# A change to a kernel

A Trainium2 kernel in raw Bass. Each change is traced through the code before it is run; then its result is given, and at the end why.

## The inputs

From the reference program:

~~~python
D_MODEL = 1024
BATCH = 1
SEQ = 1024
DEPTH = 1
DEC_BATCH = 8
DEC_SEQ = 16
PAST_LEN = 512
CHUNK = 64
SB_HEADS = 8
SB_HEAD_DIM = 64
SB_WIDTH = SB_HEADS * SB_HEAD_DIM
SB_Q_BLOCK = 128
HG_HEADS = 4
HG_KEY_DIM = 128
HG_VAL_DIM = 128
HG_KEY_WIDTH = HG_HEADS * HG_KEY_DIM
HG_VAL_WIDTH = HG_HEADS * HG_VAL_DIM
HG_BLOCK = 16
NORM_EPS = 1e-6
IN_SIZES = (SB_WIDTH, SB_WIDTH, SB_WIDTH, SB_WIDTH,
            HG_KEY_WIDTH, HG_KEY_WIDTH, HG_VAL_WIDTH, HG_VAL_WIDTH,
            D_MODEL, D_MODEL)
IN_WIDTH = sum(IN_SIZES)
kernel_name = 'stickbreak_hgrn2_streaming_step'
_drawn_inputs = setup_inputs
def setup_inputs(seed: int = 0) -> dict:
    key = jax.random.key(seed)
    ks = jax.random.split(key, 16)
    f32 = jnp.float32
    nrm = lambda k, shape: jax.random.normal(k, shape, f32)
    return {
        'x_prompt': nrm(ks[0], (BATCH, SEQ, D_MODEL)),
        'x_sample': nrm(ks[1], (DEC_BATCH, DEC_SEQ, D_MODEL)),
        'cache_sb_k': nrm(ks[2], (DEPTH, DEC_BATCH, PAST_LEN, SB_HEADS, SB_HEAD_DIM)),
        'cache_sb_v': nrm(ks[3], (DEPTH, DEC_BATCH, PAST_LEN, SB_HEADS, SB_HEAD_DIM)),
        'state_hgrn': 0.5 * nrm(ks[4], (DEPTH, DEC_BATCH, HG_HEADS, HG_KEY_DIM, HG_VAL_DIM)),
        'g_pre': 1.0 + 0.02 * nrm(ks[5], (DEPTH, D_MODEL)),
        'w_in': nrm(ks[6], (DEPTH, D_MODEL, IN_WIDTH)) * D_MODEL ** -0.5,
        'b_gate': 0.02 * nrm(ks[7], (DEPTH, 2 * D_MODEL)),
        'hg_lb_raw': 0.1 * nrm(ks[8], (DEPTH + 1, HG_KEY_WIDTH)),
        'hg_norm_g': 1.0 + 0.02 * nrm(ks[9], (DEPTH, HG_HEADS, HG_VAL_DIM)),
        'w_branch_a': nrm(ks[10], (DEPTH, SB_WIDTH, D_MODEL)) * SB_WIDTH ** -0.5,
        'w_branch_b': nrm(ks[11], (DEPTH, HG_VAL_WIDTH, D_MODEL)) * HG_VAL_WIDTH ** -0.5,
        'w_out': nrm(ks[12], (DEPTH, D_MODEL, D_MODEL)) * D_MODEL ** -0.5,
        'g_post': 1.0 + 0.02 * nrm(ks[13], (DEPTH, D_MODEL)),
    }
def setup_inputs(seed=0):
    import zlib
    import numpy as np
    out = dict(_drawn_inputs(seed))
    spreads = {}
    factors = {}
    for name, (base, spread) in spreads.items():
        noise = np.random.default_rng([zlib.crc32(name.encode()), seed]).standard_normal(out[name].shape)
        drawn = base * np.exp(spread * noise) if base else spread * noise
        out[name] = jnp.asarray(drawn.astype(out[name].dtype))
    for name, factor in factors.items():
        out[name] = (out[name] * factor).astype(out[name].dtype)
    return out
~~~

## The kernel

This version passes the check below. Parts that the changes do not touch are left out, as marked.

~~~python
from contextlib import ExitStack
import numpy as np
import concourse.bass as bass
from concourse import mybir
F32 = mybir.dt.float32
F32R = mybir.dt.float32r
ALU = mybir.AluOpType
ACT = mybir.ActivationFunctionType
P = 128
D = 1024
SEQ, STREAMS, DSEQ, PAST = 1024, 8, 16, 512
TOK = SEQ + STREAMS * DSEQ
WIN = 384
NW = TOK // WIN
KT_N = D // P
PAIRS = 4
DH = 64
QW = 512
# ... lines 19 to 23 left out
NBLK = SEQ // BLK
NT = TOK // P
NCH = SEQ // P
HB = NCH * 2 * BLK
F_END, F_HK, F_HQ, F_K, F_Q, F_ALL, F_START, F_W = 0, 40, 72, 104, 120, 136, 144, 160
# ... lines 29 to 39 left out
STEPS = attention_steps()
assert len(STEPS) == NS
def diagonal(n):
    wd, j, _ = STEPS[n]
    return j >= 4 * wd
def first_col(n):
    wd, j, _ = STEPS[n]
# ... lines 47 to 80 left out
GATE_B_SLOT = (8, 7, 6, 8, 7, 8, 7, 8)
def slot_user_before(dm, kind):
    slot = dm if kind == 0 else GATE_B_SLOT[dm]
# ... lines 84 to 90 left out
    return max(i for i, (c, _) in enumerate(PROLOGUE) if c == g) + 1
# ... lines 92 to 100 left out
def tile_rank(n):
    wd, j, _ = STEPS[n]
# ... lines 103 to 108 left out
SW = PAST + P
# ... lines 110 to 114 left out
def build(nc, xT, wch, ckT, cv, st, c1, c2, yT, okT, ov, osp, oss, spill):
    with ExitStack() as ctx:
# ... lines 117 to 124 left out
        def take(name, shape, dt=F32):
            o = off[0]
            off[0] += 4 * int(np.prod(shape[1:]))
            off[0] += (-off[0]) % 32
            return at(name, shape, dt, o), o
        def over(offset):
            o = [offset]
            def place(name, shape, dt=F32):
                t = at(name, shape, dt, o[0])
                o[0] += 4 * int(np.prod(shape[1:]))
                return t
            return place
        def sem(name):
            return ctx.enter_context(nc.semaphore(name))
        xh, _ = take("xh", [P, KT_N, TOK], F32R)
        xl, _ = take("xl", [P, KT_N, TOK], F32R)
# ... lines 141 to 147 left out
        k1, _ = take("k1", [P, C1_W])
        lbv, _ = take("lbv", [P, 5, 4])
        ngate, _ = take("ngate", [P, 16])
# ... lines 151 to 159 left out
        qT, kT, zA, v_nat, hq, kb, lf, i_nat, zB = stage
# ... lines 161 to 163 left out
        HIGH = {2: at("wh_2", wide, F32R, home["hq"]), 3: at("wh_3", wide, F32R, home["kb"]), 4: at("wh_4", wide, F32R, home["i_nat"])}
# ... lines 165 to 167 left out
        KT_, kt_o = take("KTc", [P, STREAMS, PAST])
        V_, v_o = take("Vc", [P, STREAMS, 4, P])
        KS = [at(f"KS{h}", [P, SEQ], F32R, v_o + 4 * SEQ * h) for h in range(2)]
        QS = [at(f"QS{h}", [P, SEQ], F32R, v_o + 4 * SEQ * (2 + h)) for h in range(2)]
        k2, _ = take("k2", [P, C2_W])
        qbd, _ = take("qbd", [P, STREAMS, 2, DSEQ])
        kTs, _ = take("kTs", [P, P])
        vs, _ = take("vs", [P, P])
        zAs, _ = take("zAs", [P, P])
        tmpT = [take(f"tmpT{i}", [P, WIN])[0] for i in range(2)]
        ones_x, zero_x = kTs, hq
        negtri_r, _ = take("negtri_r", [P, P], F32R)
        rows_r, _ = take("rows_r", [P, P], F32R)
        bm, _ = take("bm", [P, NBLK + STREAMS])
        be, _ = take("be", [P, NBLK + STREAMS])
        fac, _ = take("fac", [P, F_W])
# ... lines 184 to 189 stand in the diff
        SPL = [take(f"SPL{i}", [P, QW], F32R)[0] for i in range(2)]
        RT = [take(f"RT{h}", [P, QW], F32R)[0] for h in range(2)]
        zr = [take(f"zr{i}", [P, QW])[0] for i in range(4)]
        aw_o = off[0] + 4 * QW
        Aw = [take(f"Aw{i}", [P, QW])[0] for i in range(3)]
        place = over(bt_o)
        Es = place("Es", [P, 2, SW])
        CUs = place("CUs", [P, 2, SW])
        As = place("As", [P, 5, 256])
        EK = place("EK", [P, TOK])
        EQ = place("EQ", [P, TOK])
        Os = place("Os", [P, 256])
        place = over(bt_o)
        KB = place("KB", [P, HB + 2 * BLK])
        QB = place("QB", [P, HB])
# ... lines 205 to 213 stand in the diff
        QA = place("QA", [P, SEQ])
# ... lines 215 to 224 stand in the diff
        hsq = place("hsq", [P, 4 * P])
        hrs = place("hrs", [P, 4 * P])
        OC, HSQ, HRS = (oc, oc, oc_s), (hsq, hsq, hsq_s), (hrs, hrs, hrs_s)
        place = over(kt_o)
        xw = [place(f"xw{w}", [P, KT_N, WIN]) for w in range(2)]
        xsq = [place(f"xsq{i}", [P, 2, WIN]) for i in range(2)]
        place = over(bt_o)
# ... lines 232 to 235 left out
        place = over(work)
        gh = place("gh", [P, KT_N, TOK], F32R)
        graw = place("graw", [P, KT_N, TOK])
        gl = at("gl", [P, KT_N, TOK], F32R, work + 4 * KT_N * TOK)
        place = over(work)
        yb = place("yb", [P, KT_N, TOK])
        ysq, ysa, yrs = ([place(f"{name}{w}", [P, WIN]) for w in range(NW)] for name in ("ysq", "ysa", "yrs"))
        no4 = place("no4", [P, P])
        bank = [ctx.enter_context(nc.psum_tensor(f"bank{i}", [P, 512], F32)) for i in range(8)]
        CH, Z, OB, TB, XB = bank[0:2], bank[2:5], bank[5], bank[6], bank[7]
# ... lines 246 to 252 left out
        negtri, negones, causal, hgmask, hgmask_s, smask, reset, reset_s, rows4, rows8 = (
# ... lines 254 to 328 left out
        s_ge = sem("block_decay_log")
        s_EX = sem("decay_exp")
        s_hqd = sem("queries_decayed")
        s_hki = sem("keys_grown")
# ... lines 333 to 343 stand in the diff
        s_KV = sem("block_updates")
        s_ch = sem("state_step")
        s_h3 = sem("hgrn_out")
        s_oc = sem("hgrn_out_copied")
# ... lines 348 to 354 left out
        s_ss = sem("sample_state")
# ... lines 356 to 378 left out
        def need(eng, s, v):
            if v > 0:
                eng.wait_ge(s, v)
# ... lines 382 to 411 left out
        def _(sp):
# ... lines 413 to 416 left out
            def load_x(w, half):
                rows = 4 if w else 2
# ... lines 419 to 492 left out
        def _(pe):
            def product(g, w, q, n=None):
# ... lines 495 to 500 left out
                for m in range(8 * q, 8 * q + 8):
# ... lines 502 to 506 left out
                    rows = xl if part == 1 else xh
# ... lines 508 to 533 left out
            def first_pair(w):
                cols, pair = slice(w * WIN, (w + 1) * WIN), [(4 * w + i, PROLOGUE[4 * w + i][0]) for i in range(2)]
                for n, c in pair:
# ... lines 537 to 539 left out
                    for k in range(KT_N):
                        if k % 2 == 0:
                            pe.wait_ge(s_xhi, 4 * w + k // 2 + 1)
                        nc.tensor.matmul(CH[n % 2][:, 0:WIN], high_of(c)[:, k, :], xh[:, k, cols], start=(k == 0), stop=False,
                                         skip_group_check=True)
                        nc.tensor.matmul(CH[n % 2][:, 0:WIN], low_of(c)[:, k, :], xh[:, k, cols], start=False, stop=False,
                                         skip_group_check=True)
# ... lines 547 to 575 left out
            for p in range(PAIRS):
                need(pe, s_ch, NCH * p)
                need(pe, s_atm, NT * p)
                need(pe, s_ss, 2 * p)
                late = []
                for n in range(B_STEPS):
                    if n < NS:
                        wd, j, h = STEPS[n]
                        c0, t = first_col(n), NS * p + n
                        if n == 0:
                            pe.wait_ge(s_qkh, 6 * (p + 1))
# ... lines 587 to 593 stand in the diff
                            need(pe, s_S, SUMS * p + sums_until(n - 4))
                        c0 = row_col(n)
                        keys, queries = slice(j * P, (j + 1) * P), slice(wd * QW + c0, (wd + 1) * QW)
                        nc.tensor.matmul(ZB[n % 4][:, c0:QW], KS[h][:, keys], QS[h][:, queries], start=True, stop=False)
                        nc.tensor.matmul(ZB[n % 4][:, c0:QW], KS[h][:, keys], QL[h][:, queries],
# ... lines 599 to 602 left out
                    if 2 <= n <= NS + 1:
# ... lines 604 to 606 left out
                        def add(weights, rows, lo):
                            return nc.tensor.matmul(ZB[m % 4][:, lo:QW], weights, rows[:, lo:QW], start=False, stop=True,
                                                    skip_group_check=True)
                        if q == 0:
                            pe.wait_ge(s_cr, 3)
                            pe.wait_ge(s_sp, t + 1)
                            i = add(negtri, E[m % 2], c0)
# ... lines 614 to 623 left out
                    if n >= 4 and n % 2 == 0:
                        wd, j, _ = STEPS[n - 4]
# ... lines 626 to 634 left out
                        for h in range(2):
                            r = slice(DH * h, DH * h + DH)
                            nc.tensor.matmul(OB[r, c0:QW], v_nat[:, j * P + DH * h:j * P + DH * h + DH],
                                             Aw[(n - 4 + h) % 3][:, c0:QW], start=(j == 4 * wd + 3), stop=(j == 0),
                                             skip_group_check=True).then_inc(s_av, 1)
# ... lines 640 to 644 left out
                for m in range(A_STEPS):
# ... lines 646 to 667 left out
                    if m == 2:
                        pe.wait_ge(s_gA, 2 * (p + 1))
                        pe.wait_ge(s_ate, p + 1)
                        for g in range(2):
                            nc.tensor.matmul(OB[:, P * g:P * g + P], As[:, 4, P * g:P * g + P], vs[:, :], start=(g == 0), stop=True,
                                             skip_group_check=True)
                        pe.wait_ge(s_kv[1], 16 * (p + 1))
                        for j in (3, 2, 1, 0):
                            for n in range(STREAMS):
                                g, r = divmod(n, 4)
                                i = nc.tensor.matmul(OB[32 * r:32 * r + 32, P * g:P * g + P], As[:, j, 32 * n:32 * n + 32],
                                                     V_[:, n, j, :], start=False, stop=True, skip_group_check=True)
# ... lines 680 to 685 left out
                    if m >= 3:
                        c = m - 3
                        pieces, mid = A_PIECES[m], len(A_PIECES[m]) // 2
                        before, between, after = {7: (pieces[:mid], [], pieces[mid:]), NT: ([], pieces, [])}.get(
                            c, ([], pieces[:mid], pieces[mid:]))
                        for x in before:
                            product(8 + 8 * p + x // 9, x // 3 % 3, x % 3)
# ... lines 693 to 699 stand in the diff
                            nc.tensor.transpose(XB[:, 0:P], KA[:, cols] if c < NCH else lf[:, cols], ident).then_inc(s_kt, 1)
                            pe.wait_ge(s_hqd, p + 1)
                            pe.wait_ge(s_hki, p + 1)
                            need(pe, s_atm, NT * p + c)
                            need(pe, s_ato, NCH * p + c)
                            i = nc.tensor.matmul(Z[2][:, 0:P], kb[:, cols], hq[:, cols], start=True, stop=True)
                            if c < NCH:
                                h0 = 2 * BLK * c
                                nc.tensor.matmul(Z[2][:, P:P + 64], lf[:, cols], Q1[:, h0:h0 + 64], start=True, stop=True)
                                i = nc.tensor.matmul(Z[2][:, P + 64:2 * P], KB[:, h0:h0 + P], QB[:, h0:h0 + 64],
# ... lines 710 to 713 left out
                        if 1 <= c <= NT:
                            b = c - 1
                            pe.wait_ge(s_kn, NT * p + b + 1)
                            if b < NCH:
                                if b == 0:
                                    pe.wait_ge(s_te, 6 * (p + 1))
                                if b >= 2:
                                    pe.wait_ge(s_ch, NCH * p + b - 1)
                                mm = nc.tensor.matmul(Z[b % 2][:, 0:P], kn[b % 2][:, :], i_nat[:, b * P:(b + 1) * P],
# ... lines 723 to 737 stand in the diff
                        if 2 <= c <= NT + 1:
                            b = c - 2
                            if b == 0:
                                pe.wait_ge(s_gs, 2 * (p + 1))
                            if b in (4, 8):
                                pe.wait_ge(s_oc, 3 * p + b // 4)
                            pe.wait_ge(s_atm, NT * p + b + 1)
                            o0 = P * (b % 4)
                            if b < NCH:
                                pe.wait_ge(s_ato, NCH * p + b + 1)
                            i = nc.tensor.matmul(OB[:, o0:o0 + P], i_nat[:, b * P:(b + 1) * P], attm[b % 3][:, :],
                                                 start=True, stop=True)
                            if 0 < b < NCH:
                                pe.wait_ge(s_ch, NCH * p + b)
                                i = nc.tensor.matmul(OB[:, o0:o0 + P], St[b % 4][:, :], QA[:, b * P:(b + 1) * P],
                                                     start=False, stop=True, skip_group_check=True)
                            elif b == NCH:
                                pe.wait_ge(s_S0m, p + 1)
                                for s in range(STREAMS):
                                    i = nc.tensor.matmul(OB[:, o0 + DSEQ * s:o0 + DSEQ * s + DSEQ], S0s[:, s, :],
                                                         hq[:, SEQ + DSEQ * s:SEQ + DSEQ * s + DSEQ], start=False, stop=True,
                                                         skip_group_check=True)
                            i.then_inc(s_h3, 1)
                        if c in MS_STEP:
                            g = MS_STEP.index(c)
# ... lines 763 to 770 stand in the diff
                    else:
                        for x in A_PIECES[m]:
                            product(8 + 8 * p + x // 9, x // 3 % 3, x % 3)
                    if p + 1 < PAIRS:
                        for w12 in late:
# ... lines 776 to 780 left out
            for g in range(GATE_G0 + 4, OUT_G0):
# ... lines 782 to 791 left out
                for w in range(NW):
# ... lines 793 to 795 left out
                    for half, bk in ((0, UA[n % 2]), (1, UB[n % 2])):
                        for m in range(12):
# ... lines 798 to 802 left out
                            rows = gl if part == 1 else gh
# ... lines 804 to 806 left out
            def y_square_sum(w, last):
                if last:
                    pe.wait_ge(s_yq, 20 + 2 * w)
                    nc.tensor.matmul(Z[w][:, 0:WIN], no4[:, :], ysq[w][:, :], start=False, stop=True).then_inc(s_yn, 1)
# ... lines 811 to 827 left out
        def _(act):
# ... lines 829 to 833 left out
            def tmp_free(idx):
# ... lines 835 to 840 left out
                half, r = divmod(r, 6)
# ... lines 842 to 1004 left out
            for p in range(PAIRS):
                recurrence_over(act, p - 1, norm=False)
                late = []
                for n in range(B_STEPS):
# ... lines 1009 to 1029 left out
                    if n < NS and tile_rank(n) > 0:
                        c0, t = first_col(n), NS * p + n
                        act.wait_ge(s_sp, t + 1)
                        nc.scalar.activation(SPH[n % 2][:, c0:QW], E[n % 2][:, c0:QW], ACT.Copy).then_inc(s_sph, 1)
                    if 2 <= n <= NS + 1 and STEPS[n - 2][1] > 0:
# ... lines 1035 to 1037 left out
                        nc.scalar.activation(RT[STEPS[m][2]][0:1, cols], zr[m % 4][0:1, cols], ACT.Copy).then_inc(s_Sh, 1)
# ... lines 1039 to 1051 left out
                for m in range(A_STEPS):
# ... lines 1053 to 1075 left out
                    if m == 1:
                        for g in range(2):
                            act.wait_ge(s_ast, 3 * p + g + 1)
                            nc.scalar.activation(As[:, 0:4, P * g:P * g + P], Z[g][:, :].rearrange("s (j c) -> s j c", j=4), ACT.Copy)
                        act.wait_ge(s_ast, 3 * p + 3)
                        nc.scalar.activation(As[:, 4, :], Z[2][:, 0:256], ACT.Copy).then_inc(s_ate, 1)
                    if m >= 3:
                        c = m - 3
# ... lines 1084 to 1090 stand in the diff
                                nc.scalar.activation(a[0:32, 32:64], z[0:32, P:P + 32], ACT.Copy)
                                nc.scalar.activation(a[64:96, 96:128], z[64:96, P + 32:P + 64], ACT.Copy)
                                nc.scalar.activation(a[0:64, 64:128], z[0:64, P + 64:2 * P], ACT.Copy).then_inc(s_ato, 1)
                        for g in range(3):
                            if c == MS_STEP[g]:
# ... lines 1096 to 1098 left out
                                nc.scalar.activation(HRS[g][:, 0:n], XB[:, 0:n], ACT.Ln, scale=-1.0 / P, bias=eps_col).then_inc(s_hl, 1)
                                act.wait_ge(s_hl, 3 * p + g + 1)
                                nc.scalar.activation(HRS[g][:, 0:n], HRS[g][:, 0:n], ACT.Exp, scale=-0.5).then_inc(s_hr, 1)
                        if c in OUT_STEP:
                            g = OUT_STEP.index(c)
                            n = P * (GROUPS[g][1] - GROUPS[g][0])
                            act.wait_ge(s_h3, NT * p + GROUPS[g][1])
                            need(act, s_hg, 3 * p + min(g, 1))
                            nc.scalar.activation(OC[g][:, 0:n], OB[:, 0:n], ACT.Copy).then_inc(s_oc, 1)
# ... lines 1108 to 1114 left out
            for kind in range(2):
                for w in range(NW):
                    window_gate(2, kind, w)
                    for t in RELOADS[3 * kind + w]:
                        if t == 0:
                            recurrence_over(act, PAIRS - 1)
                            act.wait_ge(s_h3, NT * PAIRS)
# ... lines 1122 to 1129 left out
            for dm, w in MERGED:
                cols = slice(w * WIN, (w + 1) * WIN)
                act.wait_ge(s_mg, 3 * dm + w + 1)
                nc.scalar.activation(xh[:, dm, cols], slots[dm][:, cols], ACT.Copy).then_inc(s_mh, 1)
            def y_rstd(w):
                act.wait_ge(s_yn, w + 1)
                nc.scalar.activation(yrs[w][:, :], Z[w][:, 0:WIN], ACT.Ln, scale=-1.0 / D, bias=eps_col).then_inc(s_yl, 1)
# ... lines 1137 to 1151 left out
        def _(dve):
            V = nc.vector
            def split_weights(g):
# ... lines 1155 to 1159 left out
                V.tensor_tensor(low_of(g)[:, :, :], raw_of(g)[:, :, :], high_of(g)[:, :, :].bitcast(F32),
                                ALU.subtract).then_inc(s_wlo, 1)
# ... lines 1162 to 1170 left out
            def low_parts(pp, what):
                if what == 0:
                    dve.wait_ge(s_qkh, 6 * pp + 2)
                    for h in range(2):
                        own, other = slice(DH * h, DH * h + DH), slice(DH * (1 - h), DH * (1 - h) + DH)
                        V.tensor_tensor(KS[h][other, :], kT[own, 0:SEQ], KS[h][own, :].bitcast(F32), ALU.subtract).then_inc(s_qkl, 1)
# ... lines 1177 to 1180 left out
                for n, (h, dst) in enumerate(((1, 1), (1, 0), (0, 1), (0, 0))):
# ... lines 1182 to 1186 left out
                    V.tensor_tensor(QL[h][to, :], qT[own, 0:SEQ], QS[h][own, :].bitcast(F32), ALU.subtract).then_inc(s_qkl, 1)
# ... lines 1188 to 1195 left out
            def turn_recurrence(p, w12):
                c, w = divmod(w12, 3)
                if c == 2:
                    turned(6 * p + 3 + w, i_nat[:, w * WIN:(w + 1) * WIN], ((s_h3, NT * p), (s_im, p)))
            def own_weights(p, g):
                dve.wait_ge(s_as, 2 * p + g + 1)
                V.scalar_tensor_tensor(Es[:, g, PAST:SW], Es[:, g, PAST:SW], BIG, smask[:, P * g:P * g + P],
                                       ALU.min, ALU.mult).then_inc(s_asm, 1)
            def later_row(p, m):
                cols = slice(row_col(m), QW)
                row = zr[m % 4][0:1, cols]
                dve.wait_ge(s_a, NS * p + m + 1)
                V.tensor_tensor(row, ZB[m % 4][0:1, cols], row, ALU.subtract).then_inc(s_S, 1)
            def later_row_low(p, m):
                h, cols = STEPS[m][2], slice(row_col(m), QW)
# ... lines 1211 to 1222 stand in the diff
                def quarters(t, o, n):
                    return t[:, o:o + n * NCH].rearrange("c (n r) -> c n r", r=n)
                own, to_mid = pairs(be, 0), pairs(bm, 0)
                end, hk, hq_ = pairs(fac, F_END), pairs(fac, F_HK), pairs(fac, F_HQ)
                V.tensor_tensor(fac[:, F_END:F_END + NBLK + STREAMS], be[:, :], bm[:, :], ALU.subtract).then_inc(s_ge, 1)
                V.tensor_tensor(halves[:, :], own[:, :, 0], own[:, :, 1], ALU.add).then_inc(s_ge, 1)
                V.tensor_copy(hq_[:, :, 0], to_mid[:, :, 0]).then_inc(s_ge, 1)
                V.tensor_tensor(hq_[:, :, 1], own[:, :, 0], to_mid[:, :, 1], ALU.add).then_inc(s_ge, 1)
                dve.wait_ge(s_ge, 9 * p + 4)
                V.tensor_copy(hk[:, :, 1], end[:, :, 1]).then_inc(s_ge, 1)
                V.tensor_tensor(hk[:, :, 0], end[:, :, 0], own[:, :, 1], ALU.add).then_inc(s_ge, 1)
                half = quarters(halves, 0, 2)
                V.tensor_tensor(fac[:, F_ALL:F_ALL + NCH], half[:, :, 0], half[:, :, 1], ALU.add).then_inc(s_ge, 1)
                V.tensor_tensor(quarters(fac, F_Q, 2), quarters(fac, F_HQ, 4)[:, :, 2:4],
                                half[:, :, 0:1].broadcast_to([P, NCH, 2]), ALU.add).then_inc(s_ge, 1)
                dve.wait_ge(s_ge, 9 * p + 6)
                V.tensor_tensor(quarters(fac, F_K, 2), quarters(fac, F_HK, 4)[:, :, 0:2],
                                half[:, :, 1:2].broadcast_to([P, NCH, 2]), ALU.add).then_inc(s_ge, 1)
            def chunk_operands(p):
                def blocks(t, n=4):
                    return t[:, 0:n * BLK * NCH].rearrange("c (n r t) -> c n r t", r=n, t=BLK)
# ... lines 1244 to 1252 left out
                scale(lambda r: blocks(KA)[:, :, r, :], lambda r: k[:, :, r, :], F_HK, 4, 2, 4).then_inc(s_hke, 1)
# ... lines 1254 to 1258 left out
                V.tensor_tensor(lf[:, SEQ:TOK].rearrange("c (n t) -> c n t", t=DSEQ), kb[:, SEQ:TOK].rearrange("c (n t) -> c n t", t=DSEQ),
                                gg[:, NBLK:, None].broadcast_to([P, STREAMS, DSEQ]), ALU.mult).then_inc(s_hke, 1)
# ... lines 1261 to 1270 left out
                scale(lambda r: blocks(QB, 2)[:, :, r - 2, :], lambda r: q[:, :, r, :], F_HQ, 4, 2, 4).then_inc(s_hke, 1)
                scale(lambda r: blocks(QA)[:, :, r, :], lambda r: q[:, :, r, :], F_HQ, 4, 0, 2)
                scale(lambda r: blocks(QA)[:, :, r, :], lambda r: q[:, :, r, :], F_Q, 2, 2, 4).then_inc(s_hke, 1)
            def gated_low(t):
                dve.wait_ge(s_gh, t + 1)
                r = graw[:, ROW_OF[t], :]
                V.tensor_tensor(gl[:, ROW_OF[t], :], r, gh[:, ROW_OF[t], :].bitcast(F32), ALU.subtract).then_inc(s_gl, 1)
            def add_squares(w):
                for r in range(1, 4):
                    dve.wait_ge(s_xsq, 4 * w + r + 1)
                    need(dve, s_xsa, 3 * w + r - 1)
                    V.tensor_tensor(xsa[w % 2][:, :, :], xsa[w % 2][:, :, :], xsq[(3 * w + r) % 2][:, :, :], ALU.add).then_inc(s_xsa, 1)
            def normed_rows(w):
                dve.wait_ge(s_xrs, w + 1)
                for k in range(KT_N):
                    V.scalar_tensor_tensor(xw[w][:, k, :], xw[w][:, k, :], gpre[:, k:k + 1], xrs[:, 0:WIN],
                                           ALU.mult, ALU.mult).then_inc(s_xn, 1)
            def low_rows(w):
                for r in range(4):
                    dve.wait_ge(s_xhi, 4 * w + r + 1)
                    t, cols = slice(2 * r, 2 * r + 2), slice(w * WIN, (w + 1) * WIN)
                    V.tensor_tensor(xl[:, t, cols], xw[w][:, t, :], xh[:, t, cols].bitcast(F32), ALU.subtract).then_inc(s_xlo, 1)
# ... lines 1293 to 1307 left out
            V.tensor_scalar(ngate[:, :], bgate, -1.0, None, ALU.mult)
            V.tensor_tensor(lbv[:, 0, :], lbraw[:, 0:4], lbraw[:, 4:8], ALU.max).then_inc(s_lb, 1)
            dve.wait_ge(s_lb, 1)
            for r in range(2):
                V.tensor_tensor(lbv[:, 1 + r, :], lbraw[:, 4 * r:4 * r + 4], lbv[:, 0, :], ALU.subtract).then_inc(s_lb, 1)
            dve.wait_ge(s_lbe, 1)
            V.tensor_tensor(lbv[:, 3, :], lbv[:, 1, :], lbv[:, 2, :], ALU.add).then_inc(s_lb, 1)
            dve.wait_ge(s_lb, 4)
            V.reciprocal(lbv[:, 3, :], lbv[:, 3, :]).then_inc(s_lb, 1)
# ... lines 1317 to 1322 stand in the diff
            for r in (0, 32):
                i = V.memset(rows_r[r:r + 1, :].bitcast(F32), 1.0)
            i.then_inc(s_cr, 1)
            dve.wait_ge(s_mt, 1)
            V.tensor_copy(smask, OB[:, 0:256]).then_inc(s_cr, 1)
# ... lines 1328 to 1332 left out
            for p in range(PAIRS):
# ... lines 1334 to 1337 left out
                for n in range(B_STEPS):
                    if n < NS:
# ... lines 1340 to 1343 left out
                        if diagonal(n):
                            i.then_inc(s_sp1, 1)
                            dve.wait_ge(s_sp1, DIAGS * p + diagonals_until(n))
                            V.tensor_tensor(e[:, c0:c0 + P], e[:, c0:c0 + P], causal, ALU.mult).then_inc(s_sp, 1)
# ... lines 1348 to 1351 left out
                    if n < NS and q > 0:
                        dve.wait_ge(s_sph, SPLITS * p + rows_until(n))
                        V.tensor_tensor(SPL[n % 2][:, c0:QW], e[:, c0:QW], SPH[n % 2][:, c0:QW].bitcast(F32),
                                        ALU.subtract).then_inc(s_spl, 1)
                    if 2 <= n <= NS + 1 and STEPS[n - 2][1] > 0:
                        later_row_low(p, n - 2)
                    if n >= 3:
                        wd, j, h = STEPS[n - 3]
                        if j == 0 and h == 1:
# ... lines 1361 to 1363 left out
                            V.tensor_tensor(z, OB[:, :], z, ALU.mult).then_inc(s_gA, 1)
                    if n == 12:
# ... lines 1366 to 1372 left out
                        for h in range(2):
                            r = slice(DH * h, DH * h + DH)
                            V.tensor_copy(qbd[r, :, h, :], qT[r, SEQ:TOK].rearrange("d (i t) -> d i t", t=DSEQ)).then_inc(s_cp, 1)
                        V.tensor_copy(kTs[:, :], kT[:, SEQ:TOK]).then_inc(s_cp, 1)
                        V.tensor_copy(vs[:, :], v_nat[:, SEQ:TOK]).then_inc(s_cp, 1)
# ... lines 1378 to 1405 left out
                for m in range(A_STEPS):
                    if m == 0:
# ... lines 1408 to 1413 left out
                        V.tensor_tensor(own, own, smask.rearrange("r (g c) -> r g c", g=2), ALU.mult).then_inc(s_spm, 1)
                        for g in range(2):
                            e = Es[:, g, 0:PAST]
                            dve.wait_ge(s_Ls, 3 * p + g + 2)
                            V.scalar_tensor_tensor(e, e, 88.0, Z[g][:, :], ALU.min, ALU.max).then_inc(s_sps, 1)
                            dve.wait_ge(s_sps, 3 * p + g + 2)
                            dve.wait_ge(s_spm, p + 1)
                            V.tensor_tensor_scan(CUs[:, g, ::-1], reset[:, 1:2].broadcast_to([P, SW]), Es[:, g, ::-1], 0.0,
                                                 ALU.mult, ALU.add).then_inc(s_scu, 1)
# ... lines 1423 to 1426 left out
                            V.tensor_tensor(CUs[:, g, PAST:SW], Z[2][:, P * g:P * g + P], CUs[:, g, PAST:SW],
                                            ALU.subtract).then_inc(s_cs, 1)
                        own_weights(p, 1)
                    if m == 1:
                        dve.wait_ge(s_EX, 5 * (p + 1))
                        V.tensor_tensor(kb[:, :], kb[:, :], EK[:, :], ALU.mult).then_inc(s_hki, 1)
                        chunk_operands(p)
                    if m == 2:
# ... lines 1435 to 1437 left out
                        V.tensor_tensor(S0s[:, :, :], S0s[:, :, :], em[:, :, None].broadcast_to([P, STREAMS, P]), ALU.mult).then_inc(s_S0m, 1)
                    if m == 3:
# ... lines 1440 to 1442 left out
                        for h in range(2):
                            r = slice(DH * h, DH * h + DH)
                            z = zAs[r, :].rearrange("d (i t) -> d i t", t=DSEQ)
                            V.tensor_tensor(z, ob[r, :, h, :], z, ALU.mult).then_inc(s_gs, 1)
                    if m >= 3:
                        c = m - 3
                        if c < NT:
                            dve.wait_ge(s_at, NT * p + c + 1)
                            if c >= 3:
# ... lines 1452 to 1460 stand in the diff
                            if b == 0:
                                V.tensor_copy(St[1][:, :], Z[0][:, 0:P]).then_inc(s_ch, 1)
                            else:
                                dve.wait_ge(s_ch, NCH * p + b)
                                if b == 3:
                                    need(dve, s_so, 16 * p)
                                if b >= 3:
                                    dve.wait_ge(s_h3, NT * p + b - 2)
                                V.scalar_tensor_tensor(St[(b + 1) % 4][:, :], St[b % 4][:, :], fac[:, F_ALL + b:F_ALL + b + 1],
                                                       Z[b % 2][:, 0:P], ALU.mult, ALU.add).then_inc(s_ch, 1)
                        if c == NT + 1:
                            dve.wait_ge(s_h3, NT * (p + 1))
                            V.tensor_tensor(S0s[:, :, :], S0s[:, :, :], gg[:, NBLK:, None].broadcast_to([P, STREAMS, P]),
# ... lines 1474 to 1484 stand in the diff
                            n = P * (t1 - t0)
                            dve.wait_ge(s_hr, 3 * p + g + 1)
                            V.tensor_tensor(OC[g][:, 0:n], OC[g][:, 0:n], HRS[g][:, 0:n], ALU.mult).then_inc(s_hg1, 1)
                            dve.wait_ge(s_hg1, 3 * p + g + 1)
                            dve.wait_ge(s_silu, 6 * p + 6)
                            V.scalar_tensor_tensor(zB[:, t0 * P:t1 * P], OC[g][:, 0:n], hgn[:, p:p + 1], zB[:, t0 * P:t1 * P],
                                                   ALU.mult, ALU.mult).then_inc(s_hg, 1)
# ... lines 1492 to 1506 left out
            def products(dm, w):
# ... lines 1508 to 1512 left out
                V.tensor_tensor(a, UA[n % 2][:, 0:WIN], a, ALU.mult).then_inc(s_ma, 1)
                V.tensor_tensor(b, UB[n % 2][:, 0:WIN], b, ALU.mult).then_inc(s_mb, 1)
            def merged_low(dm, w):
                cols = slice(w * WIN, (w + 1) * WIN)
                dve.wait_ge(s_mh, MERGED.index((dm, w)) + 1)
                V.tensor_tensor(xl[:, dm, cols], slots[dm][:, cols], xh[:, dm, cols].bitcast(F32), ALU.subtract).then_inc(s_ml, 1)
# ... lines 1519 to 1539 left out
            for w in range(NW):
# ... lines 1541 to 1543 left out
                for i, (lo, hi) in enumerate(Y_ROWS):
                    V.tensor_tensor(y[:, lo:hi, :], y[:, lo:hi, :], yrs[w][:, None, :].broadcast_to([P, hi - lo, WIN]),
                                    ALU.mult).then_inc(s_yg, 1)
# ... lines 1547 to 1549 left out
                    V.tensor_tensor(y[:, lo:hi, :], y[:, lo:hi, :], x[:, lo:hi, :], ALU.add).then_inc(s_yo, 1)
        @block.gpsimd
        def _(pool):
            G = nc.gpsimd
            def silu_product(n, idx, half, z):
                pool.wait_ge(s_sg, half + 1)
                pool.wait_ge(s_ev, n + 1)
                G.tensor_tensor(z, z, tmpT[idx % 2][:, :], ALU.mult).then_inc(s_silu, 1)
# ... lines 1558 to 1565 left out
            G.memset(zero_x[:, 0:512], 0.0).then_inc(s_warm, 1)
            G.memset(ones_x[:, :], -1.0).then_inc(s_one, 1)
            G.memset(qbd[:, :, :, :], 0.0).then_inc(s_qz, 1)
            for w12 in range(12):
                window_attention(0, w12)
            for p in range(PAIRS):
                recurrence_over(pool, p - 1, norm=False)
                for n in range(B_STEPS):
                    if 2 <= n <= NS + 1 and diagonal(n - 2):
# ... lines 1575 to 1577 left out
                        G.tensor_tensor(Aw[m % 3][:, c0:c0 + P], Aw[m % 3][:, c0:c0 + P], causal, ALU.mult).then_inc(s_am, 1)
                    for w12 in ended(B_PIECES[n]):
                        window_recurrence(p, w12)
                attention_over(pool, p)
                for m in range(A_STEPS):
                    if m == 1:
                        pool.wait_ge(s_EX, 5 * (p + 1))
                        G.tensor_tensor(hq[:, :], hq[:, :], EQ[:, :], ALU.mult).then_inc(s_hqd, 1)
# ... lines 1586 to 1593 stand in the diff
            for dm in range(8):
                for w in range(NW):
                    cols = slice(w * WIN, (w + 1) * WIN)
                    pool.wait_ge(s_mb, 3 * dm + w + 1)
                    pool.wait_ge(s_ma, 3 * dm + w + 1)
                    G.tensor_tensor(slots[dm][:, cols], slots[dm][:, cols], slots[GATE_B_SLOT[dm]][:, cols], ALU.add).then_inc(s_mg, 1)
            def add_square(k, w):
                pool.wait_ge(s_yq, (3 * k + w if k < 6 else 18 + 2 * w) + 1)
                need(pool, s_ya, 3 * (k - 2) + w + 1)
                G.tensor_tensor(ysa[w][:, :], ysa[w][:, :], ysq[w][:, :], ALU.add).then_inc(s_ya, 1)
# ... lines 1604 to 1691 left out
~~~

## The check

Each version is built for the chip and then run in the instruction-level simulator with its race detector on. The run must end, and the outputs must be finite and agree with the reference within bounds. A version can fail by a data race, a semaphore race, a deadlock, NaN or inf, wrong values, a read of memory that it has not written, or a refusal by the build. The simulator fills memory that was never written with NaN and refuses most reads of bytes that still belong to an earlier tile.

## Change 1, to the kernel above

~~~diff
--- before.py
+++ after.py
@@ -184,6 +184,7 @@
         gg = fac[:, F_END:F_END + NBLK + STREAMS]
         halves, _ = take("halves", [P, 2 * NCH])
         em, _ = take("em", [P, STREAMS])
+        odd, _ = take("odd", [P, 6])
         bt_o = off[0]
         E = [take(f"E{i}", [P, QW])[0] for i in range(2)]
         SPH = [take(f"SPH{i}", [P, QW], F32R)[0] for i in range(2)]
@@ -205,9 +206,6 @@
         Q1 = place("Q1", [P, HB])
         hrs_s = place("hrs_s", [P, P])
         attm = [place(f"attm{i}", [P, P]) for i in range(3)]
-        place = over(bt_o + 4 * 4 * SW)
-        imaskL = place("imaskL", [P, 8, P], F32R)
-        kendL = place("kendL", [P, P], F32R)
         place = over(bt_o + 4 * (4 * SW + 5 * 256))
         KA = place("KA", [P, SEQ])
         place = over(bt_o + 4 * (4 * SW + 5 * 256 + TOK))
@@ -215,10 +213,11 @@
         place = over(kt_o)
         St = [place(f"St{i}", [P, P]) for i in range(4)]
         kn = [place(f"kn{i}", [P, P]) for i in range(2)]
-        kendH = place("kendH", [P, P], F32R)
+        kend = place("kend", [P, P])
         oc_s = place("oc_s", [P, P])
         hsq_s = place("hsq_s", [P, P])
-        imaskH = place("imaskH", [P, 8, P], F32R)
+        ipair = place("ipair", [P, 2, P])
+        place("unused", [P, 6, P])
         S0s = place("S0s", [P, STREAMS, P])
         oc = place("oc", [P, 4 * P])
         place = over(aw_o)
@@ -333,11 +332,11 @@
         s_hke = sem("keys_to_block_end")
         s_S0l = sem("state_loaded")
         s_S0m = sem("state_scaled")
-        s_im = sem("values_by_block_high")
-        s_iml = sem("values_by_block_low")
+        s_im = sem("values_by_parity")
+        s_odd = sem("stream_parity")
+        s_row = sem("first_rows_product")
         s_kt = sem("keys_transposed")
         s_kn = sem("keys_natural_high")
-        s_knl = sem("keys_natural_low")
         s_at = sem("hgrn_scores")
         s_atm = sem("hgrn_scores_masked")
         s_ato = sem("hgrn_block_pairs_copied")
@@ -587,7 +586,6 @@
                             pe.wait_ge(s_qkl, 6 * (p + 1))
                         if n == 3:
                             need(pe, s_kn, NT * p)
-                            need(pe, s_knl, p)
                             need(pe, s_hl, 3 * p)
                         need(pe, s_a, t - 3)
                         if n >= 4:
@@ -693,7 +691,6 @@
                         if c < NT:
                             pe.wait_ge(s_hke, 7 * (p + 1))
                             need(pe, s_kn, NT * p + c)
-                            need(pe, s_knl, p)
                             if c >= 7:
                                 pe.wait_ge(s_hl, 3 * p + 1)
                             cols = slice(c * P, (c + 1) * P)
@@ -723,15 +720,17 @@
                                                       start=True, stop=True)
                             else:
                                 pe.wait_ge(s_im, p + 1)
-                                pe.wait_ge(s_knl, p + 1)
-                                pe.wait_ge(s_iml, p + 1)
                                 pe.wait_ge(s_ch, NCH * (p + 1))
-                                for slot in range(2):
-                                    blocks = slice(4 * slot, 4 * slot + 4)
-                                    for i, (keys, values) in enumerate(((kendH, imaskH), (kendH, imaskL), (kendL, imaskH))):
-                                        mm = nc.tensor.matmul(Z[slot][:, :], keys[:, :],
-                                                              values[:, blocks, :].rearrange("s b v -> s (b v)"),
-                                                              start=(i == 0), stop=(i == 2))
+                                pe.wait_ge(s_atm, NT * (p + 1))
+                                pe.wait_ge(s_ato, NCH * (p + 1))
+                                for r, (bk, o) in ((0, (Z[0], 0)), (2, (Z[1], 0)), (3, (Z[2], 0)), (1, (Z[0], 256))):
+                                    rows = slice(32 * r, 32 * r + 32)
+                                    if r == 1:
+                                        pe.wait_ge(s_row, p + 1)
+                                    mm = nc.tensor.matmul(bk[:, o:o + 256], kend[rows, :], ipair[rows, :, :].rearrange("s b v -> s (b v)"),
+                                                          start=True, stop=True, skip_group_check=True)
+                                    if r == 0:
+                                        mm.then_inc(s_row, 1)
                             mm.then_inc(s_KV, 1)
                         for x in after:
                             product(8 + 8 * p + x // 9, x // 3 % 3, x % 3)
@@ -763,8 +762,6 @@
                             n = P * (GROUPS[g][1] - GROUPS[g][0])
                             pe.wait_ge(s_hs, 3 * p + g + 1)
                             pe.wait_ge(s_kn, NT * p + (7 if g == 0 else 9))
-                            if g:
-                                pe.wait_ge(s_knl, p + 1)
                             if g:
                                 pe.wait_ge(s_hl, 3 * p + g)
                             nc.tensor.matmul(XB[:, 0:n], negones, HSQ[g][:, 0:n], start=True, stop=True).then_inc(s_hm, 1)
@@ -1084,7 +1081,7 @@
                         if c < NT:
                             act.wait_ge(s_kt, NT * p + c + 1)
                             need(act, s_KV, NT * p + c - 1 if c >= 2 else 0)
-                            nc.scalar.activation((kn[c % 2] if c < NCH else kendH)[:, :], XB[:, 0:P], ACT.Copy).then_inc(s_kn, 1)
+                            nc.scalar.activation((kn[c % 2] if c < NCH else kend)[:, :], XB[:, 0:P], ACT.Copy).then_inc(s_kn, 1)
                             if c < NCH:
                                 a, z = attm[c % 3], Z[2]
                                 act.wait_ge(s_atm, NT * p + c + 1)
@@ -1211,12 +1208,6 @@
                 dve.wait_ge(s_Sh, SUMS * p + sums_until(m))
                 V.tensor_tensor(RT[h][32:33, cols], zr[m % 4][0:1, cols], RT[h][0:1, cols].bitcast(F32),
                                 ALU.subtract).then_inc(s_Sl, 1)
-            def values_low(p):
-                dve.wait_ge(s_im, p + 1)
-                for b in range(STREAMS):
-                    i = V.scalar_tensor_tensor(imaskL[:, b, :], i_nat[:, SEQ:TOK], rows8[:, b:b + 1],
-                                               imaskH[:, b, :].bitcast(F32), ALU.mult, ALU.subtract)
-                i.then_inc(s_iml, 1)
             def block_factors(p):
                 def pairs(t, o):
                     return t[:, o:o + NBLK].rearrange("c (n r) -> c n r", r=2)
@@ -1317,6 +1308,9 @@
             dve.wait_ge(s_lb, 5)
             V.tensor_tensor(lbv[:, 4, :], lbv[:, 2, :], lbv[:, 3, :], ALU.mult).then_inc(s_lb, 1)
             dve.wait_ge(s_c2, 16)
+            V.tensor_tensor(odd[:, 0:4], rows8[:, 0:4], rows8[:, 4:8], ALU.add).then_inc(s_odd, 1)
+            dve.wait_ge(s_odd, 1)
+            V.tensor_tensor(odd[:, 4:6], odd[:, 0:2], odd[:, 2:4], ALU.add).then_inc(s_odd, 1)
             V.tensor_copy(negtri_r[:, :], negtri).then_inc(s_cr, 1)
             V.memset(rows_r[:, :].bitcast(F32), 0.0).then_inc(s_cr, 1)
             dve.wait_ge(s_cr, 2)
@@ -1452,9 +1446,6 @@
                                 dve.wait_ge(s_h3, NT * p + c - 2)
                             V.scalar_tensor_tensor(attm[c % 3][:, :], Z[2][:, 0:P], BIG, hgmask if c < 8 else hgmask_s,
                                                    ALU.min, ALU.mult).then_inc(s_atm, 1)
-                            if c == NCH:
-                                dve.wait_ge(s_kn, NT * (p + 1))
-                                V.tensor_tensor(kendL[:, :], XB[:, 0:P], kendH[:, :].bitcast(F32), ALU.subtract).then_inc(s_knl, 1)
                         if 1 <= c <= 8:
                             b = c - 1
                             dve.wait_ge(s_KV, NT * p + b + 1)
@@ -1474,11 +1465,11 @@
                                             ALU.mult).then_inc(s_ss1, 1)
                             dve.wait_ge(s_ss1, p + 1)
                             dve.wait_ge(s_KV, NT * (p + 1))
-                            for half in range(2):
-                                s = S0s[:, 4 * half:4 * half + 4, :].rearrange("c i v -> c (i v)")
-                                V.tensor_tensor(s, Z[half][:, :], s, ALU.add).then_inc(s_ss, 1)
-                        if c == 8:
-                            values_low(p)
+                            for b, n in ((0, 4), (1, 2), (2, 2)):
+                                s = S0s[:, 2 * b + (2 if b else 0):2 * b + (2 if b else 0) + n, :].rearrange("c i v -> c (i v)")
+                                i = V.tensor_tensor(s, Z[b][:, 0:P * n], s, ALU.add)
+                                if b != 1:
+                                    i.then_inc(s_ss, 1)
                         if c in MS_STEP:
                             g = MS_STEP.index(c)
                             t0, t1 = GROUPS[g]
@@ -1586,8 +1577,9 @@
                     if m == 4:
                         pool.wait_ge(s_te, 6 * (p + 1))
                         pool.wait_ge(s_zs, 3 * (p + 1))
-                        G.tensor_tensor(imaskH[:, :, :], i_nat[:, None, SEQ:TOK].broadcast_to([P, STREAMS, P]),
-                                        rows8[:, :, None].broadcast_to([P, STREAMS, P]), ALU.mult).then_inc(s_im, 1)
+                        pool.wait_ge(s_odd, 2)
+                        G.tensor_tensor(ipair[:, :, :], i_nat[:, None, SEQ:TOK].broadcast_to([P, 2, P]),
+                                        odd[:, 4:6, None].broadcast_to([P, 2, P]), ALU.mult).then_inc(s_im, 1)
                     if p + 1 < PAIRS:
                         for w12 in ended(A_PIECES[m]):
                             window_attention(p + 1, w12)
~~~

### Trace

**Step 1. The hunks.**
- `odd` [P,6] is taken before `bt_o`: 24 bytes, padded to 32.
- `imaskL` and `kendL` leave the area over `bt_o`.
- Over `kt_o`, `kendH` becomes F32 `kend`; `imaskH` [P,8,P] becomes `ipair` [P,2,P] plus `unused` [P,6,P].
- Semaphores: `s_iml` and `s_knl` go; `s_odd` and `s_row` come.
- PE at `n == 3` and at `c < NT` drops its `s_knl` wait.
- PE at `c == 9`: six F32R matmuls become four fp32 matmuls on 32-row slices into `Z[0]`, `Z[1]`, `Z[2]`.
- PE square sums drop `s_knl`.
- ACT writes `kend` at `c == 8`.
- DVE loses `values_low` and the `kendL` subtraction, and gains two `odd` sums.
- The DVE state update becomes three adds with two `s_ss` increments.
- Pool writes `ipair` from `odd[:, 4:6]`.

**Step 2. Layout.** `St` 2048 + `kn` 1024 + `kend` 512 + `oc_s` 512 + `hsq_s` 512 = 4608 bytes. Then `ipair` 1024 + `unused` 3072 = 4096, exactly the old `imaskH`. `S0s` and `oc` keep their offsets, and the new operands sit inside bytes already used by `kendH` and `imaskH`. The places after the removed `bt_o` overlay have explicit bases, so they keep their relative offsets. `bt_o` moves by 32 bytes, which keeps alignment. The SBUF total cannot be formed from the printed lines; growth is 32 bytes.

**Step 3. Who writes `odd` before it is read?** After `dve.wait_ge(s_c2, 16)`, columns 0..3 get `rows8[:, i] + rows8[:, i+4]`, with `s_odd` at 1. The read-back on the same engine is held by `dve.wait_ge(s_odd, 1)`, needed because a Vector read after write is not safe by queue order. Columns 4 and 5 then sum i and i+2: the even streams and the odd streams. `s_odd` reaches 2, and Pool waits for 2. Only DVE increments it, so no other count can satisfy the wait. The former products used `rows8` as a 0/1 selector per stream, so `odd[:, 4+b]` is 1 on streams of parity b.

**Step 4. Do the values match the streams?** Stream s holds sample tokens 16s to 16s+15, so rows 32r to 32r+31 hold streams 2r and 2r+1.
- r = 0: `Z[0]` columns 0..255, streams 0, 1.
- r = 1: `Z[0]` columns 256..511, streams 2, 3.
- r = 2: `Z[1]`, streams 4, 5.
- r = 3: `Z[2]`, streams 6, 7.

In DVE, (0,4) gives `S0s[:, 0:4]` from `Z[0]` columns 0..511. (1,2) starts at 2+2 = 4, giving 4:6 from `Z[1]`. (2,2) starts at 4+2 = 6, giving 6:8 from `Z[2]`. All eight match. The contraction over 32 rows drops only rows that the former mask made zero.

**Step 5. Operand rules.** Both operands are fp32 at the same start partition, one of 0, 32, 64, 96; the Trainium skill's TensorE page lists these as the row tile starts. Output is 128 partitions by 256 fp32, half a bank. Each DVE add has one PSUM input and one SBUF input. Pool touches SBUF only, and its [P,2,P] broadcasts have the form of the old [P,8,P] ones.

**Step 6. Can row tiles collide in a bank?** The Trainium skill's PSUM page says that TensorE writes from different row tiles of one tiling mode into one bank × quadrant raise an error or give silently wrong sums when they overlap. r = 0, 2, 3 use separate banks. r = 1 shares `Z[0]` with r = 0, but `pe.wait_ge(s_row, p + 1)` follows `mm.then_inc(s_row, 1)` attached to the r = 0 matmul. For p = 0 the wait is for 1, for p = 3 it is for 4, one increment per pair. r = 0 is issued earlier, so PE cannot block itself. The second `start=True` clears bits in `Z[0]`, not data, and nothing accumulates there before DVE reads these products.

**Step 7. Are the banks free at c = 9?** `Z[0]` last held b = 6 and `Z[1]` b = 7; `s_ch >= 8(p+1)` follows both DVE reads. `Z[2]` held the scores of c = 8, read by DVE into `attm` (`s_atm >= 9(p+1)`), and ACT read its pair columns up to c = 7 (`s_ato >= 8(p+1)`). Both waits are new and close the new bank. Deadlock? DVE at c = 8 needs `s_at` 9p+9 (PE at c = 8) and `s_h3` 9p+6; PE has issued 9p+7 by the end of c = 8. Its b = 7 update needs `s_KV` 9p+8, also from c = 8. The waits resolve.

**Step 8. Operands ready and reusable?** PE waits `s_kn >= 9p+9`, which is the ACT write of `kend`, and `s_im >= p+1` for `ipair`. ACT rewrites `kend` in the next pair after `s_KV >= 9(p+1)+7`, beyond the read at 9(p+1). Pool rewrites `ipair` after `s_te` for the new pair; `turn_recurrence` passes `(s_h3, NT * p)` before `i_nat` is turned, and those `s_h3` matmuls come after the four reads, as TensorE matmuls complete in program order. The body of `turned` is left out.

**Step 9. Removed waits.** Each `s_knl` wait kept `XB` from being overwritten while DVE read it for `kendL`, or announced `kendL`. That read is gone. The ACT reader is covered by `need(pe, s_kn, NT * p + c)` and, for square sums, by `NT * p + 9` when g > 0. `s_iml` announced `imaskL`, now gone; DVE's extra `i_nat` read is gone too, while Pool's is covered by `s_im` in `turn_recurrence`. No printed line still names a removed semaphore.

**Step 10. Completion of the four and readers of the state.** `s_KV` is raised once by the last matmul, r = 1. TensorE completes matmuls in program order across tiles, so r = 2 and 3 are covered and the count stays 9 per pair. DVE waits `s_KV >= 9(p+1)` and `s_ss1`. `s_ss` rises after streams 0..3 and again after 6..7. The Vector queue is strict FIFO for issue; does the second increment cover 4..5? The Vector page describes the next operation starting only after the pipeline drains. The held rule can relax that start, but the b = 2 add is the same kind and length, one pipeline deep, behind b = 1. The store waits lie in left-out lines; the total stays 2 per pair.

**Step 11. Is `Z[2]` overwritten before DVE reads it at c = 10?** Later A steps write `OB` and `XB` in the printed lines. The next pair starts with `need(pe, s_ss, 2 * p)`, which covers the third add. After the last pair, the banks of `UA`/`UB` and their first waits are left out.

**Step 12. Weighing.** No certain fault appears. The riskiest new access is r = 1 writing `Z[0]` beside r = 0, closed by `pe.wait_ge(s_row, p + 1)`; next is `Z[2]`, closed by the `s_atm` and `s_ato` waits. What remains is the unseen users of `Z[2]` after the last pair and the covering of the middle add. The forecast is that the version passes.

Verdict before the run: it passes the check (chance of passing: 82 in 100).

### Result

The version passed the check. It also gave the right result on a Trainium2 chip.

## Why change 1 passed

A near version failed with a data race:

~~~text
PsumBankConflict: PSUM bank conflict (core 0): PE WRITE(bank2) and the earlier PE WRITE(bank2) both use PSUM bank 2, partitions 0-31, and nothing orders them: the earlier instruction is PE instruction #1125 and engine PE is only synchronized with PE instructions through #1095. PSUM collision: two Tensor Engine matmuls from different row tiles (stationary operands at SBUF partitions 0 and 32, tiling mode 32x128) write the same PSUM bank quadrant (partitions 0-127 and 0-127) without ordering. The PE array runs different row tiles of one tiling mode concurrently; on trn2 this is NRT error 1004 (PSUM_COLLISION) at 4 or more fp32 columns per matmul and silently wrong sums at 1-2 columns.
[cut]
~~~

From that version to this one:

~~~diff
--- before.py
+++ after.py
@@ -335,4 +335,5 @@
         s_im = sem("values_by_parity")
         s_odd = sem("stream_parity")
+        s_row = sem("first_rows_product")
         s_kt = sem("keys_transposed")
         s_kn = sem("keys_natural_high")
@@ -721,9 +722,14 @@
                                 pe.wait_ge(s_im, p + 1)
                                 pe.wait_ge(s_ch, NCH * (p + 1))
-                                for r in (0, 2, 1, 3):
+                                pe.wait_ge(s_atm, NT * (p + 1))
+                                pe.wait_ge(s_ato, NCH * (p + 1))
+                                for r, (bk, o) in ((0, (Z[0], 0)), (2, (Z[1], 0)), (3, (Z[2], 0)), (1, (Z[0], 256))):
                                     rows = slice(32 * r, 32 * r + 32)
-                                    mm = nc.tensor.matmul(Z[r // 2][:, 256 * (r % 2):256 * (r % 2) + 256], kend[rows, :],
-                                                          ipair[rows, :, :].rearrange("s b v -> s (b v)"), start=True, stop=True,
-                                                          skip_group_check=True)
+                                    if r == 1:
+                                        pe.wait_ge(s_row, p + 1)
+                                    mm = nc.tensor.matmul(bk[:, o:o + 256], kend[rows, :], ipair[rows, :, :].rearrange("s b v -> s (b v)"),
+                                                          start=True, stop=True, skip_group_check=True)
+                                    if r == 0:
+                                        mm.then_inc(s_row, 1)
                             mm.then_inc(s_KV, 1)
                         for x in after:
@@ -1460,7 +1466,9 @@
                             dve.wait_ge(s_ss1, p + 1)
                             dve.wait_ge(s_KV, NT * (p + 1))
-                            for half in range(2):
-                                s = S0s[:, 4 * half:4 * half + 4, :].rearrange("c i v -> c (i v)")
-                                V.tensor_tensor(s, Z[half][:, :], s, ALU.add).then_inc(s_ss, 1)
+                            for b, n in ((0, 4), (1, 2), (2, 2)):
+                                s = S0s[:, 2 * b + (2 if b else 0):2 * b + (2 if b else 0) + n, :].rearrange("c i v -> c (i v)")
+                                i = V.tensor_tensor(s, Z[b][:, 0:P * n], s, ALU.add)
+                                if b != 1:
+                                    i.then_inc(s_ss, 1)
                         if c in MS_STEP:
                             g = MS_STEP.index(c)
~~~

The likeliest place to break is the group at `c == 9`. The four matmuls use `kend[rows, :]` at partitions 0, 64, 96 and 32, so each is a different row tile, and each writes 128 partitions by 256 fp32 columns.

The deciding rule comes from the Trainium skill's PSUM page and is repeated in the message: writes from different row tiles of one tiling mode into one bank × quadrant need ordering. Disjoint columns do not help.

Three blocks now have a bank each: `Z[0]`, `Z[1]`, `Z[2]`. Block r = 1 shares `Z[0]` with r = 0, and `pe.wait_ge(s_row, p + 1)` holds it until the r = 0 matmul's own `mm.then_inc(s_row, 1)`.

The near version wrote `Z[r // 2]` in the order `(0, 2, 1, 3)` with no wait. Since `Z` is `bank[2:5]`, bank 2 is `Z[0]`. The message names bank 2 and operands at partitions 0 and 32, which are r = 0 and r = 1. Blocks 2 and 3 shared `Z[1]` in the same way; the printed part does not report that pair.

Moving r = 3 to `Z[2]` adds a new writer there. The waits on `s_atm` and `s_ato` order it after the DVE and ACT reads of the scores.

The trace in hindsight. The forecast was right. Step 6 decided it: r = 0, 2, 3 in separate banks, and r = 1 behind `s_row`, one increment per pair. Step 7 closed the new use of `Z[2]` with 9(p+1) and 8(p+1). 

Step 10 rested on a guess for the middle add, which has no increment of its own: "one pipeline deep, behind b = 1" is not a completion rule. The pass settles it for the checker, and the right chip result agrees without proving the order. Steps 8 and 11 rested partly on left-out lines: the body of `turned`, and the first waits of `UA`/`UB` after the last pair. The pass leaves no race there in the checker.

To carry over. When a matmul is split into row slices of its operands, give each row tile its own PSUM bank, or make the second writer of a bank wait on a semaphore raised by the first matmul. Then check the earlier readers of any bank newly brought in.
